# A change to a kernel

A Trainium2 kernel in raw Bass. Each change is traced through the code before it is run; then its result is given, and at the end why.

## The inputs

From the reference program:

~~~python
D_MODEL = 2048
BATCH = 1
SEQ = 256
DEPTH = 1
N_MIXERS = 2
N_HEADS = 16
HEAD_DIM = 128
N_KV_GROUPS = 4
HEADS_PER_GROUP = N_HEADS // N_KV_GROUPS
CMP_BLOCK = 32
CMP_STRIDE = 16
CMP_HIDDEN = 2 * HEAD_DIM
SEL_BLOCK = 64
SEL_TOPK = 16
WINDOW = 512
Q_BLOCK = 128
N_GATES = 3
KV_WIDTH = N_KV_GROUPS * HEAD_DIM
NSA_IN_COLS = N_HEADS * HEAD_DIM + 6 * KV_WIDTH + N_GATES * N_HEADS
REL_BUCKETS = 32
REL_MAX_DIST = 128
SSM_GROUP = 16
SSM_GROUPS = D_MODEL // SSM_GROUP
SSM_STATE = 64
D_FF = ((8 * D_MODEL + 2) // 3 + 255) // 256 * 256
N_NSA_LAYERS = (DEPTH + N_MIXERS - 1) // N_MIXERS
N_S5_LAYERS = DEPTH // N_MIXERS
RMS_EPS = 1e-6
NEG_INF = -1e30
FORCE_SCORE = 1e9
CHUNK = 64
MLSTM_HEADS = 8
MLSTM_WIDTH = D_MODEL
MLSTM_HEAD_DIM = MLSTM_WIDTH // MLSTM_HEADS
QK_CONV_WIDTH = 4
POOL_GROUPS = 4
POOL_WIDTH = D_MODEL // 2
POOL_GROUP_DIM = POOL_WIDTH // POOL_GROUPS
POOL_WINDOWS = (2, 4, 8, 16)
_drawn_inputs = setup_inputs
def setup_inputs(seed=0):
    out = dict(first_inputs(seed))
    for name, value in second_inputs(seed + 1).items():
        if name != "x":
            out[name + "_2"] = value
    return out
def setup_inputs(seed=0):
    import zlib
    import numpy as np
    out = dict(_drawn_inputs(seed))
    spreads = {}
    factors = {'mix_norm_g': 3.259,
     'cmp_pos_k': 7.917,
     'mlstm_i_bias_2': 64.0,
     'qk_conv_b_2': 8.0,
     'mlstm_norm_w_2': 3.088,
     'ffn_norm_g': 4.253,
     'cmp_pos_v': 2.715}
    for name, (base, spread) in spreads.items():
        noise = np.random.default_rng([zlib.crc32(name.encode()), seed]).standard_normal(out[name].shape)
        drawn = base * np.exp(spread * noise) if base else spread * noise
        out[name] = jnp.asarray(drawn.astype(out[name].dtype))
    for name, factor in factors.items():
        out[name] = (out[name] * factor).astype(out[name].dtype)
    return out
~~~

## The kernel

This version passes the check below. Parts that the changes do not touch are left out, as marked.

~~~python
import math
from contextlib import ExitStack, contextmanager
import numpy as np
import concourse.bass as bass
from concourse import mybir
F32 = mybir.dt.float32
F32R = mybir.dt.float32r
ACT = mybir.ActivationFunctionType
ALU = mybir.AluOpType
P = 128
S = 256
D = 2048
TT = S // P
KT = D // P
# ... lines 15 to 25 left out
EPS = 1e-6
NEG = -1e30
BLK, FT = 512, 4
HB, HT = BLK // 2, FT // 2
CC = 1024
NB = KT // 2
ND = FKT // 2
RING = 4
# ... lines 34 to 36 left out
NMG = 3 * NB + NB // 2
# ... lines 38 to 41 left out
C_OUT = C_Q + 4 * NB
# ... lines 43 to 45 left out
C_MG = C_ML + 1 + 4 * NML
C_WO = C_MG + 4 * NMG
CHUNKS = C_WO + 4 * NB
NARROW = (C_G1, C_ML + NB)
B_KV, B_G1, B_VC, B_Q = 0, 8, 9, 13
B_OUT = B_Q + 2 * GROUPS
B_UP = B_OUT + 6
B_DOWN = B_UP + 4 * NUP
B_ML = B_DOWN + 8
B_MG = B_ML + 1 + 4 * 12
B_WO = B_MG + 4 * 8
NO_CROSS_Q, NO_CROSS_UP, NO_CROSS_ML = 2, 8, 16
LOW = 64
TRI = P + S
KC = 16
K1 = KC + S
O_SEL, O_CMP, O_WIN = 0, TRI, TRI + 32
PCOLS = O_WIN + TRI
# ... lines 64 to 70 stand in the diff
def real(gi, n):
    return n < HPG and (not isinstance(gi, int) or gi * HPG + n >= 0)
class Pos:
    def __init__(self, base, i=0, n=0):
        if isinstance(i, int):
            base, i, n = base + i * n, 0, 0
        assert n % RING == 0
        self.base, self.i, self.n = base, i, n
    def at(self, j):
        return self.base + j if self.n == 0 else self.i * self.n + (self.base + j)
    def slot(self, j):
        return (self.base + j) % RING
    def lap(self, j):
        lap = (self.base + j) // RING
        return lap if self.n == 0 else self.i * (self.n // RING) + lap
    def exists(self, j):
        return self.n != 0 or self.base + j < CHUNKS
    def after_first_lap(self, j):
        return self.n != 0 or self.base + j >= RING
class Chain:
    def __init__(self, engine, done):
        self.engine, self.done, self.start, self.k, self.i, self.per = engine, done, 0, 0, 0, 0
    def link(self, instruction):
        self.k += 1
        instruction.then_inc(self.done, 1)
        base = self.start + self.k
        self.engine.wait_ge(self.done, base if isinstance(self.i, int) else self.i * self.per + base)
# ... lines 98 to 106 left out
def program(nc, d):
    ctx = ExitStack()
    def sb(name, shape, dt=F32, scope=ctx):
        return scope.enter_context(nc.sbuf_tensor(name, shape, dt))
    def sem(name):
        return ctx.enter_context(nc.semaphore(name))
    raw = [sb(f"raw{n}", [P, CC]) for n in range(RING)]
    w_hl = [sb(f"w_hl{n}", [P, 2, CC], F32R) for n in range(RING)]
    x_hl = sb("x_hl", [P, KT, 2, S], F32R)
# ... lines 116 to 127 stand in the diff
        v_sw = sb("v_sw", [P, 2, TT, GROUPS * DH], scope=s1)
        bias = sb("bias", [P, HEADS, S + TT * NC], scope=s1)
        gate = sb("gate", [P, HEADS, 3, TT], scope=s1)
        g_sig = sb("g_sig", [3 * HEADS, S], scope=s1)
        q_t = sb("q_t", [P, HPG, S], scope=s1)
# ... lines 133 to 163 left out
    with ExitStack() as s3:
# ... lines 165 to 167 left out
        with ExitStack() as s3a:
# ... lines 169 to 186 left out
            dec = sq[:, 0:3, :].rearrange("p a b -> p (a b)").rearrange("p (n c) -> p n c", n=2)
            hn = cq[:, :, 3:S + 3]
        with ExitStack() as s3b:
            m_hl = sb("m_hl", [P, KT, 2, S], F32R, scope=s3b)
            m_a = sb("m_a", [P, FT, S], scope=s3b)
# ... lines 192 to 199 stand in the diff
    g_row = vm[0:MH, 1, P:P + S]
    sets = [ctx.enter_context(nc.psum_tensor(f"set{n}", [P, 2 * BLK], F32)) for n in range(2)]
    m_01 = ctx.enter_context(nc.psum_tensor("misc01", [P, 2 * BLK], F32))
    m = [m_01[:, 0:BLK], m_01[:, BLK:2 * BLK]] + [ctx.enter_context(nc.psum_tensor(f"misc{n}", [P, BLK], F32)) for n in (2, 3)]
    u_dram = nc.dram_tensor("u_dram", [HEADS, 2 * S], F32, kind="Internal").ap()
    raw_ready = [sem(f"raw_ready{n}") for n in range(RING)]
    hi_ready, lo_ready = sem("hi_ready"), sem("lo_ready")
    chunks_done = sem("chunks_done")
    taken = sem("taken")
    crossed = sem("crossed")
    x_in = [sem(f"x_in{n}") for n in range(4)]
    hi_half = sem("hi_half")
    gains_in, rel_in, small_in = sem("gains_in"), sem("rel_in"), sem("small_in")
    consts, ones_ready = sem("consts"), sem("ones_ready")
    dve_own, act_own, pool_own = sem("dve_own"), sem("act_own"), sem("pool_own")
    xh_ready, x_ready = sem("xh_ready"), sem("x_ready")
    sq_ready, stats_ready, stats_sum = sem("sq_ready"), sem("stats_ready"), sem("stats_sum")
    var_ready, rms_ready = sem("var_ready"), sem("rms_ready")
    rel_done, u_ready, u_out, bias_in = sem("rel_done"), sem("u_ready"), sem("u_out"), sem("bias_in")
    gates_sig, gates_done, gates_ready = sem("gates_sig"), sem("gates_done"), sem("gates_ready")
    blk_in_ready, blk_h_ready, blk_ready = sem("blk_in_ready"), sem("blk_h_ready"), sem("blk_ready")
    hid_ready, hid_done, hid_copied, kvc_sum, kvc_ready = sem("hid_ready"), sem("hid_done"), sem("hid_copied"), sem("kvc_sum"), sem("kvc_ready")
    vg_ready, bg_in = sem("vg_ready"), sem("bg_in")
    scores_done, masked, exps_done = sem("scores_done"), sem("masked"), sem("exps_done")
    share_ready, probs_ready = sem("share_ready"), sem("probs_ready")
    pt_done, pt_ready, o_done, o_ready = sem("pt_done"), sem("pt_ready"), sem("o_done"), sem("o_ready")
    up_sig, up_prod, fh_ready, f_ready = sem("up_sig"), sem("up_prod"), sem("fh_ready"), sem("f_ready")
    cur_in, cur_free, decay_in = sem("cur_in"), sem("cur_free"), sem("decay_in")
    first_normed, gates_normed = sem("first_normed"), sem("gates_normed")
    z_sig, pool_done, pool_ready, mix_done = sem("z_sig"), sem("pool_done"), sem("pool_ready"), sem("mix_done")
    yb_made, ybh_ready, yb_ready = sem("yb_made"), sem("ybh_ready"), sem("yb_ready")
    conv_ready, conv_sig, qkv_ready = sem("conv_ready"), sem("conv_sig"), sem("qkv_ready")
    gt_done, g2_pre, g2_log, g2_f, f_done, g_ready, g_row_done, g_row_ready, g_bc_done, decay_arg, decay_ready = (
        sem("gt_done"), sem("g2_pre"), sem("g2_log"), sem("g2_f"), sem("f_done"), sem("g_ready"), sem("g_row_done"),
        sem("g_row_ready"), sem("g_bc_done"), sem("decay_arg"), sem("decay_ready"))
    ms_done, mp_ready, mpt_done, mpt_ready = sem("ms_done"), sem("mp_ready"), sem("mpt_done"), sem("mpt_ready")
    mh_sum = sem("mh_sum")
    mh_done, mh_ready, mh_sq, mn_done = sem("mh_done"), sem("mh_ready"), sem("mh_sq"), sem("mn_done")
    dec_ready = sem("dec_ready")
    mn_var, mn_root, o_sig, zg_sig = sem("mn_var"), sem("mn_root"), sem("o_sig"), sem("zg_sig")
# ... lines 240 to 247 stand in the diff
        both = sets[unit % 2][:, :].rearrange("p (f m s) -> p f m s", f=HT, m=2)
        return both[:, :, 0, :], both[:, :, 1, :]
    def row(n):
        return rms[:, n, 0:S]
    def rows(n, count=FT):
        return row(n).unsqueeze(1).to_broadcast([P, count, S])
    def col(n, t):
        return rms[:, n, S + t:S + t + 1]
    def flat(ap):
        return ap.rearrange("p a b -> p (a b)")
    def parts(at, j):
        w, whole = w_hl[at.slot(j)], raw[at.slot(j)][:, :]
        if at.n == 0 and at.at(j) in NARROW:
            both = w[:, :, :].rearrange("p a c -> p (a c)").rearrange("p (k a c) -> p k a c", k=KT, a=2)
# ... lines 262 to 267 stand in the diff
        unit = B_ML + 1 + 2 * b
        return Pos(C_ML + 1 + b * NB, i, NML), (unit + 12 * i if isinstance(i, int) else i * 12 + unit)
    def ml_set(i, b):
        return (B_ML + (0 if isinstance(i, int) and i == 0 and b == 0 else 1)) % 2
    @block.sync
    def _(sp):
        def load(c, slot):
            sp.dma_start(raw[slot][:, :], d["weights"][c]).then_inc(raw_ready[slot], 16)
        def load_x(n):
            sp.dma_start(h[:, 4 * n:4 * n + 4, :], d["x"][:, 4 * n:4 * n + 4, :]).then_inc(x_in[n], 16)
# ... lines 278 to 284 left out
        for n in range(RING):
            sp.wait_ge(lo_ready, n + 1)
# ... lines 287 to 289 left out
        with sp.Fori(2, CHUNKS // RING) as i:
            for n in range(RING):
                sp.wait_ge(lo_ready, i * RING + (n - RING + 1))
                load(i * RING + n, n)
# ... lines 294 to 303 stand in the diff
        g = nc.gpsimd
        for dst, name in ((rel[0:BUCKETS, :], "rel"), (ohd[:, :], "ohd")):
            pool.dma_start(dst, d[name]).then_inc(rel_in, 16)
        own.link(g.memset(rel[BUCKETS:BUCKETS + 1, :], 1.0))
        own.link(g.memset(ident[:, :], 0.0))
        g.affine_select(out=ident[:, :], in_=ident[:, :], compare_op=ALU.not_equal, fill=1.0, base=0,
                        pattern=[[-1, P]], channel_multiplier=1).then_inc(consts, 1)
        pool.wait_ge(chunks_done, 2)
# ... lines 312 to 323 left out
        def load_bias(gi):
            pool.dma_start(bias_g[:, :, :], bias[:, bass.ds(gi * HPG, HPG), :]).then_inc(bg_in, 16)
# ... lines 326 to 347 left out
        with pool.Fori(1, GROUPS - 1) as gi:
            group(gi)
        group(GROUPS - 1, last_group=True)
        pool.wait_ge(chunks_done, C_ML)
        for dst, name in ((sel, "sel"), (causal, "causal"), (tri, "tri"), (g_bias[:, :], "g_bias")):
            pool.dma_start(dst, d[name]).then_inc(decay_in, 16)
        pool.dma_start(cur[:, :], d["cur"][0]).then_inc(cur_in, 16)
        pool.wait_ge(decay_ready, MH // 2)
        g.tensor_copy(dec[:, :, :], decay[:, 0:2, :]).then_inc(dec_ready, 1)
        with pool.Fori(1, 4) as i:
# ... lines 358 to 368 stand in the diff
        a = nc.scalar.activation
        def split(at, j):
            if not at.exists(j):
                return
            act.wait_ge(raw_ready[at.slot(j)], (at.lap(j) + 1) * 16)
            if at.after_first_lap(j):
                act.wait_ge(chunks_done, at.at(j) - (RING - 1))
            high, _, whole = parts(at, j)
            a(high, whole, ACT.Copy).then_inc(hi_ready, 1)
        def take_cross(done, unit, src, dst):
            act.wait_ge(chunks_done, done)
            if not isinstance(unit, int) or unit > 0:
                act.wait_ge(taken, unit)
            a(dst, src, ACT.Copy).then_inc(crossed, 1)
        def splits(at, count, extras=None, unit=None, the_set=0):
            for j in range(count):
                split(at, j + AHEAD)
                if unit is not None and j == count // 2:
                    take_cross(at.at(j), unit, sums(the_set)[1], cross[:, :, :])
                if extras and j in extras:
                    extras[j]()
            if unit is not None:
                take_cross(at.at(count), unit + 1, sums(the_set + 1)[1], cross[:, :, :])
        def operand(kt, n):
            gain = gain2[:, kt] if n is None else gains[:, n, kt]
            a(x_hl[:, kt, 0, :], h[:, kt, :], ACT.Copy, scale=gain).then_inc(xh_ready, 1)
        def root(n, count):
            act.wait_ge(var_ready, count)
            a(rms[:, n, :], rtmp[:, :], ACT.Sqrt).then_inc(rms_ready, 1)
        def square(dst, src, free, scale=1.0):
            if free is not None:
                act.wait_ge(stats_ready, free)
            return a(dst, src, ACT.Square, scale=scale)
        act.dma_start(gains[:, :, :], d["gains"]).then_inc(gains_in, 16)
# ... lines 403 to 414 left out
        a(w_hl[0][:, 0, 0:BLK], raw[0][:, 0:BLK], ACT.Copy).then_inc(hi_half, 1)
        operand(bass.ds(2, 1), MIX)
        operand(bass.ds(3, 1), MIX)
        a(w_hl[0][:, 0, BLK:], raw[0][:, BLK:], ACT.Copy).then_inc(hi_ready, 1)
# ... lines 419 to 421 left out
        def square_x(n):
            square(x_sq[n], h[:, 4 * n:4 * n + 4, :], None).then_inc(sq_ready, 1)
# ... lines 424 to 428 left out
        for n in range(2):
            def blk_high(n=n):
                act.wait_ge(blk_in_ready, 2 * n + 2)
                a(blk_hl[:, n, :, 0:GROUPS * NC], blk_in[:, :, :, :].rearrange("p l g c -> p l (g c)"),
                  ACT.Copy).then_inc(blk_h_ready, 1)
# ... lines 434 to 446 left out
        def exps(gi, n):
            act.wait_ge(masked, gi * HPG + (n + 1))
            pr = prob[n % 2]
            for b, t, lo, w in ((1, 0, O_SEL, P), (1, 1, O_SEL + P, S), (0, 0, O_CMP, NC),
                                (0, 1, O_CMP + 16, NC), (2, 0, O_WIN, P), (2, 1, O_WIN + P, S)):
                last = a(pr[:, lo:lo + w], pr[:, lo:lo + w], ACT.Exp, bias=ntop[:, b, t:t + 1],
                         accum_out=total[n % 2][:, b, t:t + 1])
# ... lines 454 to 489 left out
        def up(i, first):
# ... lines 491 to 495 left out
            a(f_hl[:, bass.ds(i * FT, FT), 0, :], f_b[:, :, :], ACT.Copy).then_inc(fh_ready, 1)
# ... lines 497 to 499 left out
        for i in range(2):
            for b in range(2):
# ... lines 502 to 506 left out
                square(sq[:, :, :], h[:, bass.ds(i * (2 * FT) + b * FT, FT), :], free).then_inc(sq_ready, 1)
# ... lines 508 to 510 left out
                last.then_inc(sq_ready, 1)
# ... lines 512 to 514 left out
        def ya_high(i):
            act.wait_ge(ya_made, i + 1)
            a(ya_hl[:, bass.ds(i * FT, FT), 0, :], hn, ACT.Copy).then_inc(yah_ready, 1)
        def mlstm(i, first):
# ... lines 519 to 533 left out
            def yb_high():
                act.wait_ge(yb_made, i + 1)
                a(yb_hl[:, bass.ds(i * 2, 2), 0, :], t2[:, 2:4, :], ACT.Copy).then_inc(ybh_ready, 1)
# ... lines 537 to 539 left out
            def decays(pair):
                act.wait_ge(decay_arg, 1)
                for k in (2 * pair, 2 * pair + 1):
                    for t in range(TT):
                        part = decay[:, k, t * P:(t + 1) * P + t * P]
# ... lines 545 to 553 left out
            def take_pmt(n):
                act.wait_ge(mpt_done, i * 2 + (n + 1))
                a(pm_t[:, :], m[1][:, 0:TRI], ACT.Copy).then_inc(mpt_ready, 1)
            def square_heads(n):
                act.wait_ge(mh_ready, i * 2 + (n + 1))
                a(t2[:, 2 * n:2 * n + 2, :], hn[:, 2 * n:2 * n + 2, :], ACT.Square).then_inc(mh_sq, 1)
            def head_root(n):
                act.wait_ge(mn_var, i * 2 + (n + 1))
                a(stat[:, n, :], stat[:, n, :], ACT.Sqrt).then_inc(mn_root, 1)
# ... lines 563 to 568 left out
        with act.Fori(1, 4) as i:
            mlstm(i, False)
        def merge(i, extras=None):
# ... lines 572 to 576 left out
            a(m_b[:, :, :], m_b[:, :, :], ACT.Sigmoid).then_inc(gb_sig, 1)
            splits(Pos(C_MG + 2 * NB, i, NMG), NB, None, i * 8 + (B_MG + 4), B_MG)
            splits(Pos(C_MG + 3 * NB, i, NMG), NB // 2, None, i * 8 + (B_MG + 6), B_MG)
            act.wait_ge(mg_made, i + 1)
            a(m_hl[:, bass.ds(i * FT, FT), 0, :], m_t[:, :, :], ACT.Copy).then_inc(mh2_ready, 1)
# ... lines 582 to 604 stand in the diff
        v = nc.vector
        tt, stt = v.tensor_tensor, v.scalar_tensor_tensor
        def split(at, j):
            if not at.exists(j):
                return
            dve.wait_ge(hi_ready, at.at(j) + 1)
            high, low, whole = parts(at, j)
            tt(low, whole, high.bitcast(F32), ALU.subtract).then_inc(lo_ready, 1)
        def splits(at, count, extras=None, urgent=None, half=None):
            for j in range(count):
                if urgent and j in urgent:
                    urgent[j]()
                split(at, j + AHEAD)
                if half and j == count // 2:
                    dve.wait_ge(chunks_done, at.at(count // 2))
                    half()
                if extras and j in extras:
                    extras[j]()
            dve.wait_ge(chunks_done, at.at(count))
        def psum(number):
            return sets[number % 2][:, :].rearrange("p (f s) -> p f s", f=FT)
        def summed(dst, unit, the_set, no_cross):
            dve.wait_ge(crossed, unit + (1 - no_cross))
            return tt(dst, sums(the_set)[0], cross[:, :, :], ALU.add)
        def halves(dst):
            return [dst[:, h * HT:(h + 1) * HT, :] for h in range(2)]
        def operand(kt, n, count):
            gain = gain2[:, kt] if n is None else gains[:, n, kt]
            dve.wait_ge(xh_ready, count)
            stt(x_hl[:, kt, 1, :], h[:, kt, :], gain, x_hl[:, kt, 0, :].bitcast(F32),
                ALU.mult, ALU.subtract).then_inc(x_ready, 1)
        def variance(count, bank=0, width=S + TT):
            dve.wait_ge(stats_sum, count)
            own.link(v.tensor_scalar(rtmp[:, 0:width], m[bank][:, 0:width], 1.0 / D, EPS, ALU.mult, ALU.add))
            v.reciprocal(rtmp[:, 0:width], rtmp[:, 0:width]).then_inc(var_ready, 1)
        v.memset(ones[:, :], 1.0).then_inc(ones_ready, 1)
# ... lines 641 to 650 left out
        tt(w_hl[0][:, 1, BLK:], raw[0][:, BLK:], w_hl[0][:, 0, BLK:].bitcast(F32), ALU.subtract).then_inc(lo_ready, 1)
# ... lines 652 to 655 left out
        def add_x_squares(dst, src, count):
            dve.wait_ge(sq_ready, count)
            own.link(tt(x_sq[dst], x_sq[dst], x_sq[src], ALU.add))
        def add_squares(src, k, count, first):
            dve.wait_ge(sq_ready, count)
            own.link(tt(src[:, 0:2, :], src[:, 0:2, :], src[:, 2:4, :], ALU.add))
            if first:
                last = tt(stat[:, k, :], src[:, 0, :], src[:, 1, :], ALU.add)
            else:
                own.link(tt(src[:, 0, :], src[:, 0, :], src[:, 1, :], ALU.add))
                last = tt(stat[:, k, :], stat[:, k, :], src[:, 0, :], ALU.add)
            last.then_inc(stats_ready, 1)
        def take(unit, the_set, no_cross, dst, norm, scale=None):
            own.link(summed(dst, unit, the_set, no_cross))
            if scale is None:
                tt(dst, dst, rows(norm, HT), ALU.mult).then_inc(taken, 1)
            else:
                stt(dst, dst, scale, rows(norm, HT), ALU.mult, ALU.mult).then_inc(taken, 1)
        def take_block(at, unit, the_set, no_cross, dst, norm, scale=None, free=None, **steps):
# ... lines 675 to 681 left out
        def take_tokens(number, dsts, norm, width=BLK):
# ... lines 683 to 689 left out
        def first_half():
            dve.wait_ge(u_out, 16)
            summed(kv_c[:, 0, 0:HT, :], B_KV, B_KV, 0).then_inc(taken, 1)
# ... lines 693 to 695 left out
        def low_sums():
            dve.wait_ge(chunks_done, NB - 1)
# ... lines 698 to 712 left out
        for n in range(2):
# ... lines 714 to 726 left out
            def take_keys(half, n=n):
                unit = B_KV + 4 + 2 * n + half
# ... lines 729 to 800 left out
        def take_head(gi, n):
            head = gi * HPG + n
            dve.wait_ge(o_done, head + 1)
            halves = "p (t s) -> p t s"
# ... lines 805 to 832 left out
        def out_block(n):
            kts = bass.ds(n * FT, FT)
# ... lines 835 to 842 left out
        for n, extras in ((2, {0: lambda: out_block(1), 1: lambda: out_operands(1, B_OUT + 2), 2: h_squares(0), 5: h_squares(1)}),
                          (3, {1: lambda: out_operands(2, B_OUT + 4), 5: h_squares(2)})):
            unit = B_OUT + 2 * n - 2
            splits(Pos(C_OUT + n * NB), NB, extras,
                   half=lambda n=n, unit=unit: add_to_h(unit, bass.ds(n * FT, HT)))
            add_to_h(unit + 1, bass.ds(n * FT + HT, HT))
        out_operands(3, B_OUT + 6)
        def up(i, first):
# ... lines 851 to 866 left out
            kts = bass.ds(i * FT, FT)
# ... lines 868 to 873 left out
        for j in range(4):
            unit = B_DOWN + 2 * j
            splits(Pos(C_DOWN + j * ND), ND, final_squares(j - 1) if j else None,
                   half=lambda unit=unit, j=j: add_to_h(unit, bass.ds(j * FT, HT)))
# ... lines 878 to 893 left out
        def ya_low(i):
            dve.wait_ge(yah_ready, i + 1)
            kts = bass.ds(i * FT, FT)
            tt(ya_hl[:, kts, 1, :], hn, ya_hl[:, kts, 0, :].bitcast(F32), ALU.subtract).then_inc(ya_ready, 1)
        def mlstm(i, first):
# ... lines 899 to 917 left out
            else:
# ... lines 919 to 921 left out
                splits(at, NB, {0: lambda: zg_times_z(i - 1), 1: lambda: zg_times_sigmoid(i - 1), 3: lambda: ya_low(i - 1)},
                       half=take_u)
# ... lines 924 to 945 left out
            def arguments(pair):
                dve.wait_ge(g_bc_done, pair + 1)
                for k in (2 * pair, 2 * pair + 1):
                    src = m[pair][:, (k % 2) * S:(k % 2) * S + S]
                    for t in range(TT):
                        part = slice(t * P, (t + 1) * P + t * P)
# ... lines 952 to 971 left out
            def yb_low():
                dve.wait_ge(ybh_ready, i + 1)
                kts = bass.ds(i * 2, 2)
# ... lines 975 to 1019 left out
            def head_probs(n):
# ... lines 1021 to 1025 left out
                for t in range(TT):
                    part = slice(t * P, (t + 1) * P + t * P)
# ... lines 1028 to 1033 left out
                for t in range(TT):
                    part = slice(t * P, (t + 1) * P + t * P)
# ... lines 1036 to 1040 left out
            def head_sum(n):
                dve.wait_ge(mh_sq, i * 2 + (n + 1))
                tt(t2[:, 2 * n, :], t2[:, 2 * n, :], t2[:, 2 * n + 1, :], ALU.add).then_inc(mh_sum, 1)
            def head_var(n):
                dve.wait_ge(mn_done, i * 2 + (n + 1))
                own.link(v.tensor_scalar(stat[:, n, :], m[3][:, 0:S], 1.0 / MD, EPS, ALU.mult, ALU.add))
                v.reciprocal(stat[:, n, :], stat[:, n, :]).then_inc(mn_var, 1)
# ... lines 1048 to 1065 left out
            splits(ml_block(i, 5)[0], NB,
                   {0: lambda: head_sum(0), 2: lambda: head_out(1), 3: lambda: head_var(0), 4: lambda: head_sum(1),
                    5: lambda: head_norm(0), 6: lambda: head_var(1), 7: together(lambda: head_norm(1), gate_out)},
                   half=lambda: take_z(0))
# ... lines 1070 to 1074 left out
        def merge(i, extras=None):
# ... lines 1076 to 1084 left out
            splits(Pos(C_MG + 2 * NB, i, NMG), NB, half=lambda: first_gated(B_MG + 4, m_a, ga_sig))
            gated(B_MG + 4, m_a, 1)
            splits(Pos(C_MG + 3 * NB, i, NMG), NB // 2, half=lambda: first_gated(B_MG + 6, m_b, gb_sig))
            gated(B_MG + 6, m_b, 1)
            dve.wait_ge(taken, i * 8 + (B_MG + 8))
            tt(m_t[:, :, :], m_a[:, :, :], m_b[:, :, :], ALU.add).then_inc(mg_made, 1)
            dve.wait_ge(mh2_ready, i + 1)
            kts = bass.ds(i * FT, FT)
            tt(m_hl[:, kts, 1, :], m_t[:, :, :], m_hl[:, kts, 0, :].bitcast(F32), ALU.subtract).then_inc(m_ready, 1)
# ... lines 1094 to 1117 stand in the diff
        def await_set(number):
            if isinstance(number, int):
                if number > 1:
                    pe.wait_ge(taken, number - 1)
            else:
                pe.wait_ge(taken, number - 1)
        def block_features(at, j, out, hl, kts, first):
            pe.wait_ge(lo_ready, at.at(j) + 1)
            w = w_hl[at.slot(j)]
            for k, kt in enumerate(kts):
                for f in range(FT):
                    c = slice(k * BLK + f * P, k * BLK + (f + 1) * P)
                    o = out[:, f * S:(f + 1) * S]
                    starts = first and k == 0 and f % 2 == 0
                    mm(o, w[:, 0, c], hl[:, kt, 0, :], start=starts, stop=False, skip_group_check=True)
                    mm(o, w[:, 0, c], hl[:, kt, 1, :], start=False, stop=False, skip_group_check=True)
                    last = mm(o, w[:, 1, c], hl[:, kt, 0, :], start=False, stop=True, skip_group_check=True)
            return last
        def block_tokens(at, j, out, hl, kts, first):
            pe.wait_ge(lo_ready, at.at(j) + 1)
            w = w_hl[at.slot(j)]
            for k, kt in enumerate(kts):
                for t in range(TT):
                    o = out[:, t * BLK:(t + 1) * BLK]
                    c = slice(k * BLK, (k + 1) * BLK)
                    x = slice(t * P, (t + 1) * P)
# ... lines 1144 to 1149 stand in the diff
            tiles = [(k, kt, f) for k, kt in enumerate(kts) for f in range(HT)]
            def high():
                for k, kt, f in tiles:
                    c = slice(k * HB + f * P, k * HB + (f + 1) * P)
                    last = mm(out[:, f * 2 * S:(f + 1) * 2 * S], w[:, 0, c], hl[:, kt, :, :], start=first and k == 0, stop=low_first,
                              skip_group_check=True)
                return last
            def low():
                pe.wait_ge(lo_ready, at.at(j) + 1)
                for k, kt, f in tiles:
                    c = slice(k * HB + f * P, k * HB + (f + 1) * P)
                    last = mm(out[:, f * 2 * S + S:(f + 1) * 2 * S], w[:, 1, c], hl[:, kt, 0, :], start=False,
                              stop=not low_first, skip_group_check=True)
# ... lines 1163 to 1168 left out
        def unit_tokens(at, j, out, hl, kts, first, low_first):
            w = w_hl[at.slot(j)]
            tiles = [(k, kt, t) for k, kt in enumerate(kts) for t in range(TT)]
            pe.wait_ge(lo_ready, at.at(j) + 1)
# ... lines 1173 to 1187 left out
        def chunk(at, j, wait, emit):
            pe.wait_ge(hi_ready, at.at(j) + 1)
            if wait:
                pe.wait_ge(*wait)
            emit().then_inc(chunks_done, 1)
        def unit(at, j0, number, the_set, n, ready, hl, emit, steps, first_wait=None):
# ... lines 1194 to 1197 left out
            for j in range(n):
                kts = range(4 * j, 4 * j + 4)
# ... lines 1200 to 1203 left out
        def gemm(at, number, the_set, n=NB, ready=None, hl=x_hl, emit=(unit_features, unit_features), steps=None,
                 first_wait=None):
            for half in range(2):
                unit(at, half * (n // 2), number + half, the_set + half, n // 2, ready if half == 0 else None, hl,
                     emit[half], steps, first_wait if half == 0 else None)
        def narrow(at, out):
            pe.wait_ge(lo_ready, at.at(0) + 1)
            w = w_hl[at.slot(0)][:, :, :].rearrange("p a c -> p (a c)")
            for kt in range(KT):
                last = mm(out[:, 0:2 * S], w[:, kt * 2 * LOW:(kt + 1) * 2 * LOW], x_hl[:, kt, :, :], start=kt == 0, stop=kt == KT - 1,
                          skip_group_check=True)
            last.then_inc(chunks_done, 1)
# ... lines 1216 to 1220 left out
        def relative():
            pe.wait_ge(rel_in, 32)
            pe.wait_ge(consts, 1)
            mm(m[3][0:HEADS, :], rel[:, :], ohd[:, :], start=True, stop=True).then_inc(rel_done, 1)
        def stats(k, bank, count):
            pe.wait_ge(stats_ready, count)
# ... lines 1227 to 1229 left out
            last.then_inc(stats_sum, 1)
        def first_chunk(j):
# ... lines 1232 to 1244 left out
            for k, kt, f in tiles:
                c = slice(k * HB + f * P, k * HB + (f + 1) * P)
                last = mm(out[:, f * 2 * S + S:(f + 1) * 2 * S], w[:, 1, c], x_hl[:, kt, 0, :], start=False, stop=True,
                          skip_group_check=True)
# ... lines 1249 to 1263 left out
        def compression(at, j, out, n, kts):
            pe.wait_ge(lo_ready, at.at(j) + 1)
            w = w_hl[at.slot(j)]
            for k, kt in enumerate(kts):
                last = mm(out, blk_hl[:, n, kt, :], w[:, :, k * CH:(k + 1) * CH], start=kt == 0, stop=kt == CB - 1,
                          skip_group_check=True)
# ... lines 1270 to 1347 left out
        gemm(Pos(C_Q), B_Q, B_Q, steps={2: hidden, 4: compressed}, first_wait=B_VC + 1)
# ... lines 1349 to 1354 left out
        at, slot = Pos(C_OUT), 0
        for block_no, j0, count in ((0, 0, 6), (1, 0, 6), (0, 6, 2), (1, 6, 2)):
            for j in range(j0, j0 + count):
                kts = (2 * j, 2 * j + 1)
# ... lines 1359 to 1374 left out
        with pe.Fori(0, 2) as i:
            for b in range(2):
                gemm(Pos(C_DOWN + b * ND, i, 2 * ND), i * 4 + (B_DOWN + 2 * b), B_DOWN, n=ND, hl=f_hl,
                     ready=(lambda kt: (f_ready, kt // FT + 1)) if b == 0 else None)
        def mlstm(i, first):
# ... lines 1380 to 1383 left out
            gemm(at, number, ml_set(i, 0), emit=(unit_tokens, unit_features),
                 ready=operand_ready(2 * KT) if first else None, steps={5: norms} if first else None)
# ... lines 1386 to 1419 left out
            def forget_sums():
# ... lines 1421 to 1423 left out
                mm(m[3][:, MH:2 * MH], tri, g_t[:, 0, 1, :], start=False, stop=True).then_inc(f_done, 1)
# ... lines 1425 to 1472 left out
            def head_squares(n):
# ... lines 1474 to 1476 left out
                mm(m[3][:, 0:S], ones[:, :], t2[:, 2 * n, :], start=True, stop=True).then_inc(mn_done, 1)
            gemm(ml_block(i, 4)[0], ml_block(i, 4)[1], ml_set(i, 4),
                 steps={1: lambda: head_scores(0), 3: lambda: head_transposes(0), 4: lambda: head_values(0),
                        5: lambda: head_scores(1), 7: lambda: head_transposes(1)})
            gemm(ml_block(i, 5)[0], ml_block(i, 5)[1], ml_set(i, 5),
# ... lines 1482 to 1485 left out
        with pe.Fori(0, 4) as i:
            gemm(Pos(C_MG, i, NMG), i * 8 + B_MG, B_MG)
            gemm(Pos(C_MG + NB, i, NMG), i * 8 + (B_MG + 2), B_MG)
            gemm(Pos(C_MG + 2 * NB, i, NMG), i * 8 + (B_MG + 4), B_MG, hl=ya_hl,
# ... lines 1490 to 1505 stand in the diff
    if n < exact:
        return n
    large = np.log(np.float32(n) / np.float32(exact)) / np.float32(math.log(MAX_DIST / exact))
    return min(exact + int(np.float32(large) * np.float32(BUCKETS - exact)), BUCKETS - 1)
def shape_constants():
# ... lines 1511 to 1516 left out
    t = np.arange(S).reshape(TT, P).T
# ... lines 1518 to 1534 left out
def blocks(w):
    k, n = w.shape
    return w.reshape(k // (2 * P), 2, P, n // BLK, BLK).transpose(3, 0, 2, 1, 4).reshape(n // BLK, k // (2 * P), P, CC)
def halves(w):
    k, n = w.shape
    return w.reshape(k // (4 * P), 4, P, n // BLK, 2, HB).transpose(3, 4, 0, 2, 1, 5).reshape(n // BLK, k // (2 * P), P, CC)
def lay_out(a):
    def vec(x):
        return x.reshape(-1, P).T
# ... lines 1544 to 1546 left out
    part = [w_in[:, kvw + n * k_width:kvw + (n + 1) * k_width] for n in range(6)]
    first = halves(part[0])[0].reshape(2, NB // 2, P, CC).transpose(1, 0, 2, 3).reshape(NB, P, CC)
    stream = [first] + [halves(part[n])[0] for n in (1, 2, 4)]
# ... lines 1550 to 1556 left out
        stream.append(np.stack([blocks(part[n])[0], compress], axis=1).reshape(2 * NB, P, CC))
# ... lines 1558 to 1566 left out
    at = 0
    cols = {}
    for name, width in (("q", D), ("k", D), ("v", D), ("o", D), ("z", D), ("gates", 2 * MH), ("u", len(POOLS) * PG),
                        ("zb", len(POOLS) * PG), ("ga", D), ("gb", D)):
        cols[name] = w2[:, at:at + width]
        at += width
    big = {n: halves(cols[n]) for n in ("q", "k", "v", "o", "z", "ga", "gb")}
    for i in range(4):
        uz = np.concatenate([cols["u"][:, i * PG:(i + 1) * PG], cols["zb"][:, i * PG:(i + 1) * PG]], axis=1)
        stream.append(halves(uz)[0])
        if i == 0:
            stream.append(gate_chunk(cols["gates"]))
        stream += [big[n][i] for n in ("q", "k", "v", "o", "z")]
# ... lines 1580 to 1586 stand in the diff
    cur = np.concatenate([
        conv.transpose(2, 4, 1, 3, 0).reshape(4, P, 2 * FT * 5),
        a["mlstm_norm_w_2"][0].reshape(4, FT, P).transpose(0, 2, 1),
        a["pool_scale_2"][0].reshape(4, 2, P).transpose(0, 2, 1),
        a["pool_w_2"][0].reshape(4, 2, P, PG).transpose(0, 2, 1, 3).reshape(4, P, 2 * PG),
        band.reshape(4, TT, P, S).transpose(0, 2, 1, 3).reshape(4, P, TT * S),
    ], axis=2)
    return {
# ... lines 1595 to 1601 stand in the diff
        "g_bias": np.broadcast_to(np.concatenate([a["mlstm_i_bias_2"][0], a["mlstm_f_bias_2"][0]]), (P, 2 * MH)),
        "cur": cur,
        **constants,
    }
def kernel(**inputs):
    import concourse.bacc as bacc
    from concourse.bass_utils import run_bass_kernel_spmd
# ... lines 1609 to 1615 stand in the diff
~~~

## The check

Each version is built for the chip and then run in the instruction-level simulator with its race detector on. The run must end, and the outputs must be finite and agree with the reference within bounds. A version can fail by a data race, a semaphore race, a deadlock, NaN or inf, wrong values, a read of memory that it has not written, or a refusal by the build. The simulator fills memory that was never written with NaN and refuses most reads of bytes that still belong to an earlier tile. The race detector takes semaphore waits and drains, with what follows from them, as order. Queue order serves between TensorE's matmuls and transposes, except in the row-tile case below; on another engine it does not order a compute instruction's write after an earlier compute instruction's read, whatever the distance. It also counts as data races, when nothing orders them, two engines on one PSUM bank and 32-partition quadrant, reads included; two matmuls from different row tiles of one tiling mode into one bank and quadrant; and two Pool instructions in which different Q7 cores both read or both write the same 16 partitions, the cores being counted from each operand's start partition. A wait on an engine's compute instruction covers its earlier compute instructions. Most reads of SBUF or PSUM bytes last written under another tensor's name are refused, padding included.

## Change 1, to the kernel above

~~~diff
--- before.py
+++ after.py
@@ -64,7 +64,7 @@
 Q_CONV, K_CONV, N_W, P_SC, P_W = 0, 20, 40, 44, 46
 P_BAND = P_W + TT * PG
 CUR = P_BAND + TT * S
-MIX, FFN, FINAL, PRE, POST = range(5)
+MIX, FFN, FINAL, PRE = range(4)
 WARM_UP = 14
 ATT_SLOTS = 12
 ML_LINKS = 32
@@ -116,12 +116,12 @@
     h = sb("h", [P, KT, S])
     ident = sb("ident", [P, P])
     ones = sb("ones", [P, P])
-    gains = sb("gains", [P, 5, KT])
+    gains = sb("gains", [P, 4, KT])
     gain2 = sb("gain2", [P, KT])
     stat = sb("stat", [P, 2, S])
     sq = sb("sq", [P, FT, S])
     cross = sb("cross", [P, HT, S])
-    rms = sb("rms", [P, 5, S + TT])
+    rms = sb("rms", [P, 4, S + TT])
     rtmp = sb("rtmp", [P, S + TT])
     with ExitStack() as s1:
         k_all = sb("k_all", [P, GROUPS, KC + 2 * S], scope=s1)
@@ -192,8 +192,13 @@
             m_b = sb("m_b", [P, FT, S], scope=s3b)
             m_t = sb("m_t", [P, FT, S], scope=s3b)
     with ExitStack() as s4:
-        out_t = sb("out_t", [P, KT, S], scope=s4)
-        y_t = sb("y_t", [P, KT, S], scope=s4)
+        y_t = sb("y_t", [P, TT, D], scope=s4)
+        h_t = sb("h_t", [P, TT, 2, BLK], scope=s4)
+        post_row = sb("post_row", [P, D], scope=s4)
+        post_sq = sb("post_sq", [P, TT, 4], scope=s4)
+        post_part = sb("post_part", [P, TT], scope=s4)
+        post_var = sb("post_var", [P, TT], scope=s4)
+        post = sb("post", [P, TT], scope=s4)
     sel = oz[0:MH, :, :].rearrange("p a b -> p (a b)")
     causal = vm[:, 0, 0:TRI]
     tri = vm[:, 1, 0:P]
@@ -240,8 +245,10 @@
     ya_made, yah_ready, ya_ready = sem("ya_made"), sem("yah_ready"), sem("ya_ready")
     ga_sig, gb_sig, mg_made, mh2_ready, m_ready = (
         sem("ga_sig"), sem("gb_sig"), sem("mg_made"), sem("mh2_ready"), sem("m_ready"))
+    post_in, half_out, out_taken, out_squared = sem("post_in"), sem("half_out"), sem("out_taken"), sem("out_squared")
+    first_out_ready, ht_done, ht_taken = sem("first_out_ready"), sem("ht_done"), sem("ht_taken")
+    post_var_ready, post_ready, y_scaled = sem("post_var_ready"), sem("post_ready"), sem("y_scaled")
     y_ready, y2_ready, y_out = sem("y_ready"), sem("y2_ready"), sem("y_out")
-    out_sq, y_scaled = sem("out_sq"), sem("y_scaled")
     k_flat = k_all[:, :, :].rearrange("p g k -> p (g k)")
     x_sq = [sq[:, :, :], q_t[:, :, :]] + [k_flat[:, n * FT * S:(n + 1) * FT * S].rearrange("p (a s) -> p a s", s=S) for n in range(2)]
     def sums(unit):
@@ -262,6 +269,8 @@
             return both[:, :, 0, :], both[:, :, 1, :], whole.rearrange("p (k c) -> p k c", k=KT)
         return w[:, 0, :], w[:, 1, :], whole
     block = ctx.enter_context(nc.Block())
+    def piece(tile, t, q):
+        return tile[:, t, q * BLK:(q + 1) * BLK]
     def ml_block(i, b):
         if isinstance(i, int) and i == 0 and b == 0:
             return Pos(C_ML), B_ML
@@ -294,10 +303,11 @@
         for c in range(CHUNKS // RING * RING, CHUNKS):
             sp.wait_ge(lo_ready, c - RING + 1)
             load(c, c % RING)
-        for n, ready, count in ((0, y_ready, 1), (1, y_ready, 2), (2, y2_ready, 1), (3, y_ready, 3)):
+        for t, q, ready, count in ((0, 0, y_ready, 1), (0, 1, y_ready, 2), (0, 2, y2_ready, 1), (1, 0, y_ready, 3),
+                                   (0, 3, y2_ready, 2), (1, 1, y_ready, 4), (1, 3, y2_ready, 3), (1, 2, y_ready, 5)):
             sp.wait_ge(ready, count)
-            sp.dma_start(d["out"][:, 4 * n:4 * n + 4, :], y_t[:, 4 * n:4 * n + 4, :]).then_inc(y_out, 16)
-        sp.wait_ge(y_out, 64)
+            sp.dma_start(piece(d["out"], t, q), piece(y_t, t, q)).then_inc(y_out, 16)
+        sp.wait_ge(y_out, 8 * 16)
     @block.gpsimd
     def _(pool):
         own = Chain(pool, pool_own)
@@ -358,11 +368,11 @@
             pool.wait_ge(cur_free, i)
             g.tensor_copy(dec[:, :, :], decay[:, bass.ds(i * 2, 2), :]).then_inc(dec_ready, 1)
             pool.dma_start(cur[:, :], d["cur"][i]).then_inc(cur_in, 16)
-        pool.wait_ge(rms_ready, 5)
-        pool.wait_ge(y_scaled, 3)
-        part = y_t[:, 2 * FT:3 * FT, :]
-        own.link(g.tensor_tensor(part, part, rows(POST), ALU.mult))
-        g.tensor_tensor(part, part, h[:, 2 * FT:3 * FT, :], ALU.add).then_inc(y2_ready, 1)
+        pool.wait_ge(chunks_done, C_WO)
+        pool.dma_start(post_row[:, :], bass.AP(tensor=d["post"].tensor, offset=0, ap=[[0, P], [1, D]])).then_inc(post_in, 16)
+        for n, (t, q) in enumerate(((0, 2), (0, 3), (1, 3))):
+            pool.wait_ge(y_scaled, n + 1)
+            g.tensor_tensor(piece(y_t, t, q), piece(y_t, t, q), h_t[:, t, q - 2, :], ALU.add).then_inc(y2_ready, 1)
     @block.scalar
     def _(act):
         own = Chain(act, act_own)
@@ -582,23 +592,45 @@
         merge(0, {0: lambda: zg_sigmoid(3), 2: lambda: ya_high(3)})
         with act.Fori(1, 4) as i:
             merge(i)
-        def scale_y(n):
-            act.wait_ge(taken, B_WO + 2 * n + 2)
-            for kt in range(n * FT, (n + 1) * FT):
-                last = a(y_t[:, kt, :], out_t[:, kt, :], ACT.Copy, scale=gains[:, POST, kt:kt + 1])
-            last.then_inc(y_scaled, 1)
-        def square_out(n):
-            act.wait_ge(taken, B_WO + 2 * n + 2)
-            square(sq[:, :, :], out_t[:, n * FT:(n + 1) * FT, :], n + 13).then_inc(sq_ready, 1)
-        for n in range(4):
-            splits(Pos(C_WO + n * NB), NB, {2: lambda n=n: scale_y(n - 1), 1: lambda n=n: square_out(n - 1)} if n else None,
-                   B_WO + 2 * n, B_WO)
-        act.wait_ge(stats_ready, 16)
-        for k in range(2):
-            act.wait_ge(taken, B_WO + 7 + k)
-            a(sq[:, 2 * k:2 * k + 2, :], out_t[:, 3 * FT + 2 * k:3 * FT + 2 * k + 2, :], ACT.Square).then_inc(out_sq, 1)
-        root(POST, 5)
-        scale_y(3)
+        def take_rows(n):
+            act.wait_ge(ht_done, n + 1)
+            for t in range(TT):
+                last = a(h_t[:, t, n, :], m[2 * t + n][:, :], ACT.Copy)
+            last.then_inc(ht_taken, 1)
+        def square_out(n, t):
+            if n < 3:
+                act.wait_ge(chunks_done, C_WO + (n + 1) * NB)
+            elif t == 0:
+                act.wait_ge(half_out, 1)
+            else:
+                act.wait_ge(chunks_done, CHUNKS)
+            if n > 0:
+                act.wait_ge(out_squared, 2 * n + t - 1)
+            a(flat(sq[:, 2 * t:2 * t + 2, :]), sets[(B_WO + n) % 2][:, t * BLK:(t + 1) * BLK], ACT.Square,
+              accum_out=post_sq[:, t, n:n + 1]).then_inc(out_squared, 1)
+        def scale_out(t, q):
+            a(piece(y_t, t, q), piece(y_t, t, q), ACT.Copy, scale=post[:, t:t + 1]).then_inc(y_scaled, 1)
+        def post_root(t):
+            act.wait_ge(post_var_ready, t + 1)
+            a(post[:, t:t + 1], post_var[:, t:t + 1], ACT.Sqrt).then_inc(post_ready, 1)
+        def squares_out(n):
+            return {t: lambda t=t: square_out(n, t) for t in range(TT)}
+        splits(Pos(C_WO), NB, {4: lambda: take_rows(0), 6: lambda: take_rows(1)})
+        splits(Pos(C_WO + NB), NB, squares_out(0))
+        splits(Pos(C_WO + 2 * NB), NB, squares_out(1))
+        splits(Pos(C_WO + 3 * NB), NB, squares_out(2) | {2: lambda: a(stat[:, 0, 0:1], ones[:, 0:1], ACT.Sqrt)})
+        square_out(3, 0)
+        post_root(0)
+        square_out(3, 1)
+        act.wait_ge(post_ready, 1)
+        act.wait_ge(out_taken, 5)
+        scale_out(0, 2)
+        act.wait_ge(out_taken, 7)
+        scale_out(0, 3)
+        post_root(1)
+        act.wait_ge(post_ready, 2)
+        act.wait_ge(out_taken, 8)
+        scale_out(1, 3)
     @block.vector
     def _(dve):
         own = Chain(dve, dve_own)
@@ -1094,24 +1126,47 @@
         merge(0, {0: lambda: zg_times_z(3), 1: lambda: zg_times_sigmoid(3), 3: lambda: ya_low(3)})
         with own.loop(1, 4, 8) as i:
             merge(i)
-        def out_taken(n, half):
-            kt = n * FT + half * HT
-            unit = B_WO + 2 * n + half
-            summed(out_t[:, kt:kt + HT, :], unit, unit, NO_CROSS_ML).then_inc(taken, 1)
-        def first_layer_out(kt):
-            stt(h[:, kt, :], h[:, kt, :], gains[:, FINAL, kt:kt + 1], row(FINAL), ALU.mult, ALU.mult)
-        for n in range(4):
-            splits(Pos(C_WO + n * NB), NB, {j: lambda kt=n * FT + j: first_layer_out(kt) for j in range(FT)} |
-                   ({5: lambda n=n: add_squares(sq, 0, 16 + n, n == 1)} if n else {}),
-                   half=lambda n=n: out_taken(n, 0))
-            out_taken(n, 1)
-        variance(5, width=S)
-        dve.wait_ge(rms_ready, 5)
-        for n in (0, 1, 3):
-            dve.wait_ge(y_scaled, n + 1)
-            part = y_t[:, n * FT:(n + 1) * FT, :]
-            own.link(tt(part, part, rows(POST), ALU.mult))
-            tt(part, part, h[:, n * FT:(n + 1) * FT, :], ALU.add).then_inc(y_ready, 1)
+        def first_layer_out(j):
+            for kt in (2 * j + KT // 2, 2 * j + KT // 2 + 1):
+                kt %= KT
+                last = stt(h[:, kt, :], h[:, kt, :], gains[:, FINAL, kt:kt + 1], row(FINAL), ALU.mult, ALU.mult)
+            last.then_inc(first_out_ready, 1)
+        def take_out(n, t):
+            dve.wait_ge(out_squared, 2 * n + t + 1)
+            tt(piece(y_t, t, n), sets[(B_WO + n) % 2][:, t * BLK:(t + 1) * BLK], post_row[:, n * BLK:(n + 1) * BLK],
+               ALU.mult).then_inc(out_taken, 1)
+        def takes_out(n):
+            return {t: lambda t=t: take_out(n, t) for t in range(TT)}
+        def first_squares():
+            dve.wait_ge(out_squared, 6)
+            own.link(v.tensor_reduce(post_part[:, :], post_sq[:, :, 0:3], mybir.AxisListType.X, ALU.add))
+            own.link(v.tensor_scalar(post_part[:, :], post_part[:, :], 1.0 / D, EPS, ALU.mult, ALU.add))
+        def post_variance(t):
+            dve.wait_ge(out_squared, 7 + t)
+            own.link(stt(post_var[:, t:t + 1], post_sq[:, t, 3:4], 1.0 / D, post_part[:, t:t + 1], ALU.mult, ALU.add))
+            v.reciprocal(post_var[:, t:t + 1], post_var[:, t:t + 1]).then_inc(post_var_ready, 1)
+        def finish(t, q, rows):
+            stt(piece(y_t, t, q), piece(y_t, t, q), post[:, t:t + 1], rows, ALU.mult, ALU.add).then_inc(y_ready, 1)
+        splits(Pos(C_WO), NB, {j: lambda j=j: first_layer_out(j) for j in range(NB)})
+        dve.wait_ge(post_in, 16)
+        splits(Pos(C_WO + NB), NB, takes_out(0))
+        splits(Pos(C_WO + 2 * NB), NB, takes_out(1))
+        splits(Pos(C_WO + 3 * NB), NB - 1, takes_out(2) | {3: first_squares})
+        post_variance(0)
+        take_out(3, 0)
+        dve.wait_ge(ht_done, 4)
+        dve.wait_ge(post_ready, 1)
+        finish(0, 0, m[0][:, :])
+        post_variance(1)
+        dve.wait_ge(chunks_done, CHUNKS)
+        take_out(3, 1)
+        finish(0, 1, m[1][:, :])
+        dve.wait_ge(post_ready, 2)
+        dve.wait_ge(out_taken, 2 * 4)
+        finish(1, 0, m[2][:, :])
+        finish(1, 1, m[3][:, :])
+        dve.wait_ge(ht_taken, 2)
+        finish(1, 2, h_t[:, 1, 0, :])
     @block.tensor
     def _(pe):
         mm = nc.tensor.matmul
@@ -1144,6 +1199,20 @@
                     mm(o, hl[:, kt, 0, x], w[:, 0, c], start=first and k == 0, stop=False, skip_group_check=True)
                     mm(o, hl[:, kt, 0, x], w[:, 1, c], start=False, stop=False, skip_group_check=True)
                     last = mm(o, hl[:, kt, 1, x], w[:, 0, c], start=False, stop=True, skip_group_check=True)
+            return last
+        def block_tokens_apart(at, j, out, hl, kts):
+            pe.wait_ge(lo_ready, at.at(j) + 1)
+            w = w_hl[at.slot(j)]
+            for t in range(TT):
+                for k, kt in enumerate(kts):
+                    o = out[:, t * BLK:(t + 1) * BLK]
+                    c = slice(k * BLK, (k + 1) * BLK)
+                    x = slice(t * P, (t + 1) * P)
+                    mm(o, hl[:, kt, 0, x], w[:, 0, c], start=False, stop=False, skip_group_check=True)
+                    mm(o, hl[:, kt, 0, x], w[:, 1, c], start=False, stop=False, skip_group_check=True)
+                    last = mm(o, hl[:, kt, 1, x], w[:, 0, c], start=False, stop=True, skip_group_check=True)
+                if t == 0:
+                    last.then_inc(half_out, 1)
             return last
         def unit_features(at, j, out, hl, kts, first, low_first):
             w = w_hl[at.slot(j)]
@@ -1490,16 +1559,31 @@
                  ready=lambda kt: (ya_ready, kt // FT + 1))
             gemm(Pos(C_MG + 3 * NB, i, NMG), i * 8 + (B_MG + 6), B_MG, n=NB // 2, hl=yb_hl,
                  ready=lambda kt: (yb_ready, kt // 2 + 1))
-        with pe.Fori(0, 2) as i:
-            for b in range(2):
-                gemm(Pos(C_WO + b * NB, i, 2 * NB), i * 4 + (B_WO + 2 * b), B_WO, hl=m_hl,
-                     ready=(lambda kt: (m_ready, kt // FT + 1)) if b == 0 else None)
-        pe.wait_ge(stats_ready, 16)
-        mm(m[0][:, 0:S], ones[:, :], stat[:, 0, :], start=True, stop=False)
-        for f in range(FT):
-            pe.wait_ge(out_sq, f // 2 + 1)
-            last = mm(m[0][:, 0:S], ones[:, :], sq[:, f, :], start=False, stop=f == FT - 1)
-        last.then_inc(stats_sum, 1)
+        def rows_by_tokens(n):
+            pe.wait_ge(first_out_ready, 2 * n + 2)
+            if n >= 2:
+                pe.wait_ge(ht_taken, n - 1)
+            for t in range(TT):
+                for f in range(FT):
+                    kt = (n * FT + f + KT // 2) % KT
+                    last = nc.tensor.transpose(m[2 * t + n % 2][:, f * P:(f + 1) * P], h[:, kt, t * P:(t + 1) * P], ident[:, :])
+            last.then_inc(ht_done, 1)
+        for n in range(4):
+            if n < 2:
+                pe.wait_ge(taken, B_WO - 1 + n)
+            else:
+                pe.wait_ge(out_taken, 2 * n - 2)
+                pe.wait_ge(out_squared, 2 * n - 2)
+            at, out = Pos(C_WO + n * NB), sets[(B_WO + n) % 2]
+            for j in range(NB):
+                kts = (2 * j, 2 * j + 1)
+                wait = (m_ready, kts[1] // FT + 1) if n == 0 else None
+                if n == 3 and j == NB - 1:
+                    chunk(at, j, wait, lambda: block_tokens_apart(at, j, out, m_hl, kts))
+                else:
+                    chunk(at, j, wait, lambda: block_tokens(at, j, out, m_hl, kts, j == 0))
+                if n * NB + j in (3, 5, 7, 9):
+                    rows_by_tokens((n * NB + j - 3) // 2)
     ctx.close()
 def bucket(n):
     exact = BUCKETS // 2
@@ -1580,7 +1664,7 @@
     pa, pb = halves(a["w_proj_mlstm_2"][0]), halves(a["w_proj_pool_2"][0])
     for i in range(4):
         stream += [big["ga"][i], big["gb"][i], pa[i], pb[i]]
-    stream += list(halves(a["w_out_2"][0]))
+    stream += list(blocks(a["w_out_2"][0]))
     constants, band = shape_constants()
     conv_w, conv_b = a["qk_conv_w_2"][0], a["qk_conv_b_2"][0]
     conv = np.concatenate([conv_w, conv_b[None]], axis=0).reshape(5, 2, 4, FT, P)
@@ -1595,7 +1679,8 @@
         "x": a["x"][0].T.reshape(KT, P, S).transpose(1, 0, 2),
         "weights": np.concatenate(stream, axis=0),
         "gains": np.stack([vec(a["mix_norm_g"][0]), vec(a["ffn_norm_g"][0]), vec(a["final_norm_g"]),
-                           vec(a["norm_pre_w_2"][0]), vec(a["norm_post_w_2"][0])], axis=1),
+                           vec(a["norm_pre_w_2"][0])], axis=1),
+        "post": a["norm_post_w_2"][0].reshape(1, D),
         "rel": a["rel_bias"],
         "w2": np.stack([a["cmp_w2_k"][0].reshape(2, P, DH), a["cmp_w2_v"][0].reshape(2, P, DH)]).transpose(2, 0, 1, 3),
         "pos": np.stack([a["cmp_pos_k"][0].T, a["cmp_pos_v"][0].T], axis=1),
@@ -1609,7 +1694,7 @@
     nc = bacc.Bacc("TRN2", target_bir_lowering=False, num_devices=1)
     arrays = {f"in_{k}": np.ascontiguousarray(v) for k, v in lay_out({k: np.asarray(v) for k, v in inputs.items()}).items()}
     d = {k[3:]: nc.dram_tensor(k, v.shape, mybir.dt.from_np(v.dtype), kind="ExternalInput").ap() for k, v in arrays.items()}
-    d["out"] = nc.dram_tensor("out", (P, KT, S), F32, kind="ExternalOutput").ap()
+    d["out"] = nc.dram_tensor("out", (P, TT, D), F32, kind="ExternalOutput").ap()
     program(nc, d)
     r = run_bass_kernel_spmd(nc, [arrays], core_ids=[0])
-    return r.results[0]["out"].transpose(1, 0, 2).reshape(D, S).T.reshape(1, S, D)
+    return r.results[0]["out"].transpose(1, 0, 2).reshape(1, S, D)
~~~

### Trace

1. Hunks in order.
- Constants: `POST` removed; `gains` and `rms` shrink to 4 rows.
- s4: `y_t` becomes [P, TT, D]; new `h_t`, `post_row`, `post_sq`, `post_part`, `post_var`, `post`; `out_t` gone. This scope follows s3, so it can share bytes with `m_hl`, `m_a`, `m_b`, `m_t` and other s3 tensors.
- Semaphores: `post_in`, `half_out`, `out_taken`, `out_squared`, `first_out_ready`, `ht_done`, `ht_taken`, `post_var_ready`, `post_ready` added; `out_sq` removed.
- `piece` helper: 512-column slices.
- SP: eight stores waiting on `y_ready` and `y2_ready`.
- Pool: broadcast DMA into `post_row` after `chunks_done >= C_WO`; three adds with `h_t`.
- ACT: `take_rows` (m banks to `h_t`), `square_out` (`sets` to `sq`, `post_sq`), a spare Sqrt into `stat`, `post_root`, `scale_out`.
- DVE: `first_layer_out` in pairs, `take_out` (`sets` to `y_t`), `first_squares`, `post_variance`, `finish`.
- PE: `block_tokens_apart`, `rows_by_tokens` (transposes into m[0..3]), token-major output matmul.
- Host: `blocks` for `w_out_2`, `post` input, output shape.

2. Space and aliasing in s4. Bytes per partition: `y_t` 16384, `h_t` 8192, `post_row` 8192, small tensors about 56; total about 32.8 KB, against 32768 before. Growth is small. Offsets from the scope base: `y_t` 0–16K, `h_t` 16–24K, `post_row` 24–32K. The question: do these overlap `m_hl` (32768 bytes), which the output matmul reads until the last chunk? In s3, tensors of lines 165–167 come before s3b; those lines are left out. The names `ya_hl` (32768 bytes, 16 kts × 2 × 256 × 4) and `yb_hl` (8 kts, 16384 bytes) are used in both mlstm and merge, so they must live in s3 outside s3a and s3b. In the passing code `out_t` at the base was written while `m_hl` was still read, and `y_t` up to 28K too, so the first 28K is not `m_hl`. The small tensors at 32K onward fall on s3 tensors there, consistent with the end of `ya_hl` and with `yb_hl`, last read by PE before chunk `C_WO`. Exact order rests on unseen lines.

3. `post_row` DMA waits `chunks_done >= C_WO`: PE's merge reads of `ya_hl` are complete. The writes of `ya_hl` by ACT and DVE precede `ya_ready`, which PE waited on. DVE's `ya_low` read also precedes `ya_ready`. Ordered. DVE waits `post_in` 16 before `take_out`.

4. PSUM `sets` reuse. Merge trip 3 uses units B_MG+24..31 with sets B_MG, B_MG+1 alternating; B_WO = B_MG+32, same parity. n=0 writes set B_WO%2 after `taken >= B_WO-1`, meaning unit B_WO-2 taken: same set. n=1 waits `taken >= B_WO`. n=2 waits `out_taken` 2 and `out_squared` 2 (n=0 both halves); n=3 waits 4. Closed. `take_out` waits `out_squared >= 2n+t+1`, so ACT has finished that bank before DVE reads it; the other t is another bank. At n=3, t=0: `half_out` fires after all bank-0 matmuls; PE then writes bank 1 only. `start` comes on j=0, k=0 per bank. Correct.

5. Transposes. `rows_by_tokens(n)` at chunks 3, 5, 7, 9 for n=0..3 waits `first_out_ready >= 2n+2`. `first_layer_out(j)` scales kts 8+2j, 9+2j mod 16; n=0 needs kts 8–11 (j=0,1), n=2 needs kts 0–3 (j=4,5). Match. n=0 writes m[0], m[2]; n=1 m[1], m[3]. `take_rows(0)` copies m[0], m[2] to `h_t[:, t, 0]` = features block 2. n=2 waits `ht_taken` 1, n=3 waits 2. Final: m[0]=(t0,q0), m[1]=(t0,q1), m[2]=(t1,q0), m[3]=(t1,q1), as `finish` uses. Earlier readers of the m banks were in mlstm, behind waits on DVE and ACT that PE has since taken (`m_ready`, `hi_ready`). `h_t` writes follow `ht_done`, after the merge matmuls.

6. Deadlock. `AHEAD` is left out; RING=4 bounds it at 3. DVE `first_layer_out(7)` follows `split(7+AHEAD)`, needing `hi_ready` for chunk ≤10, which needs `chunks_done` ≥ 7. PE needs it after chunk 9. `rows_by_tokens(2)` after chunk 7 needs DVE j=5 (chunk ≤8, `chunks_done` ≥5) and ACT `take_rows(0)` at j=4. `take_rows(1)` at j=6 follows split of chunk ≤9, needing `chunks_done` ≥6, and `ht_done` 2 after chunk 5. No cycle. Last DVE `splits(..., NB-1)` covers chunks up to 6+AHEAD ≥ 7 if AHEAD ≥ 1, and waits CHUNKS−1. `first_squares` at j=3 waits `out_squared` 6, given at ACT j=1.

7. Same-engine hazards on ACT. `square_out(n,t)` rewrites `sq` half t after `out_squared >= 2n+t-1`, its previous writer. For n=0 there is no wait; earlier `sq` users, such as the mlstm `dec` alias, are far behind cross-engine waits. The spare Sqrt writes `stat[:, 0, 0:1]`, last read by DVE `head_norm` in mlstm, covered by later DVE waits (`mg_made`). `scale_out(0,2)` waits `post_ready` 1 and `out_taken` 5 (n=2,t=0). (0,3): 7. (1,3): `post_ready` 2, 8. Counts agree.

8. DVE tail. `take_out` order: counts 1..6, then (3,0)=7, (3,1)=8. `finish(0,0)` reads `y_t(0,0)`, written by DVE's own `take_out(0,0)`: the `own.link` in `first_squares` and `post_variance` waits on a later DVE instruction, which covers it. `finish(0,1)` likewise. `finish(1,·)` waits `out_taken` 8. `post_var` column t: linked stt, reciprocal, then ACT via `post_var_ready`. `post_variance(0)` reads `post_part` after a link. `post_sq` reads wait `out_squared` 6, 7, 8. The `Chain` after `own.loop` is left out; the passing code linked there too through `variance`, and `add_squares`, so counts resume. PSUM: `finish` takes one PSUM input; `ht_done` 4 covers the transposes; ACT's reads of m[0..3] precede them via `ht_taken`. `take_out(3,1)` after `out_squared` 8.

9. Pool adds. `y_scaled` n+1 covers `scale_out` and the earlier `take_rows` on ACT. All operands start at partition 0 in SBUF. The three adds touch different columns, each core on its own partitions. Pieces: (0,2)+`h_t[0,0]`, (0,3)+`h_t[0,1]`, (1,3)+`h_t[1,1]`; DVE does (1,2). Right blocks.

10. SP counts. `y_ready` order (0,0),(0,1),(1,0),(1,1),(1,2) = 1..5; `y2_ready` (0,2),(0,3),(1,3) = 1..3. Table matches. Each semaphore has one incrementing engine. `last.then_inc(half_out)` is the t=0 matmul; the returned `last` is t=1, so no instruction carries two increments.

11. Removed waits and values. `first_layer_out` reads `row(FINAL)` and `h` as before. `CHUNKS` unchanged: `blocks` gives 4×8 chunks. y = (out·post_row)·rsqrt(mean+EPS) + h; sqrt of the reciprocal. `accum_out` gives one sum per instruction into a distinct column, as in `exps`. `post_sq` is fully written before reads. Output reshape: token t·128+p. Correct.

12. Weighing. No printed line yields a race, cycle or wrong index. Riskiest new access: PE transposes overwriting m[0]/m[2] while ACT copies them, closed by `pe.wait_ge(ht_taken, n - 1)`; next the s4 aliasing of the small `post_*` tensors, resting on unseen allocations. The forecast is a pass.

Verdict before the run: it passes the check (chance of passing: 66 in 100).

### Result

The version passed the check. It also gave the right result on a Trainium2 chip.

## Why change 1 passed

A near version failed with a data race:

~~~text
PsumBankConflict: PSUM bank conflict (core 0): DVE READ(set0) and the earlier Activation READ(set0) both use PSUM bank 0, partitions 0-31, and nothing orders them: the earlier instruction is Activation instruction #1212 and engine DVE is only synchronized with Activation instructions through #1211.
Prior Instruction I-2614 : ACT Activation wait:S[chunks_done]>=706 out=[dt.float32@sq_set:[[1024, 128], [1, 512]], dt.float32@post_sq_set:[[8, 128], [1, 1]]] in=[dt.float32@set0_set:[[1024, 128], [1, 512]], 0, 1, 0] func=ActivationFunctionType.Square  update:S[out_squared]++1
[cut]
~~~

From that version to this one:

~~~diff
--- before.py
+++ after.py
@@ -605,5 +605,7 @@
             else:
                 act.wait_ge(chunks_done, CHUNKS)
-            a(flat(sq[:, 0:2, :]), sets[(B_WO + n) % 2][:, t * BLK:(t + 1) * BLK], ACT.Square,
+            if n > 0:
+                act.wait_ge(out_squared, 2 * n + t - 1)
+            a(flat(sq[:, 2 * t:2 * t + 2, :]), sets[(B_WO + n) % 2][:, t * BLK:(t + 1) * BLK], ACT.Square,
               accum_out=post_sq[:, t, n:n + 1]).then_inc(out_squared, 1)
         def scale_out(t, q):
@@ -619,9 +621,10 @@
         splits(Pos(C_WO + 3 * NB), NB, squares_out(2) | {2: lambda: a(stat[:, 0, 0:1], ones[:, 0:1], ACT.Sqrt)})
         square_out(3, 0)
+        post_root(0)
         square_out(3, 1)
-        post_root(0)
         act.wait_ge(post_ready, 1)
+        act.wait_ge(out_taken, 5)
+        scale_out(0, 2)
         act.wait_ge(out_taken, 7)
-        scale_out(0, 2)
         scale_out(0, 3)
         post_root(1)
@@ -1130,4 +1133,5 @@
             last.then_inc(first_out_ready, 1)
         def take_out(n, t):
+            dve.wait_ge(out_squared, 2 * n + t + 1)
             tt(piece(y_t, t, n), sets[(B_WO + n) % 2][:, t * BLK:(t + 1) * BLK], post_row[:, n * BLK:(n + 1) * BLK],
                ALU.mult).then_inc(out_taken, 1)
@@ -1149,16 +1153,15 @@
         splits(Pos(C_WO + 2 * NB), NB, takes_out(1))
         splits(Pos(C_WO + 3 * NB), NB - 1, takes_out(2) | {3: first_squares})
-        dve.wait_ge(half_out, 1)
+        post_variance(0)
         take_out(3, 0)
-        post_variance(0)
-        dve.wait_ge(chunks_done, CHUNKS)
-        take_out(3, 1)
-        post_variance(1)
-        dve.wait_ge(out_taken, 2 * 4)
         dve.wait_ge(ht_done, 4)
         dve.wait_ge(post_ready, 1)
         finish(0, 0, m[0][:, :])
+        post_variance(1)
+        dve.wait_ge(chunks_done, CHUNKS)
+        take_out(3, 1)
         finish(0, 1, m[1][:, :])
         dve.wait_ge(post_ready, 2)
+        dve.wait_ge(out_taken, 2 * 4)
         finish(1, 0, m[2][:, :])
         finish(1, 1, m[3][:, :])
~~~

The weakest point is the new token-major output stage, where each finished bank of `sets` has two readers. ACT's `square_out(n, t)` and DVE's `take_out(n, t)` both read `sets[(B_WO + n) % 2][:, t * BLK:(t + 1) * BLK]`, 512 fp32 columns, one whole bank. The rule comes from the Trainium skill, page "PSUM — Partial Sum Buffer": two engines on one bank and quadrant at once collide, reads against reads included, and colliding readers mostly get wrong data. The check counts the same as a race.

The line that keeps it right is `dve.wait_ge(out_squared, 2 * n + t + 1)` in `take_out`. `square_out(n, t)` gives increment number 2n+t+1, so the product starts only after the square of that bank has completed. Meanwhile ACT moves to the other t, another bank.

The near version lacked that wait. Its message names I-2614, the ACT Square reading `set0`, bank 0, writing `sq` and `post_sq` and raising `out_squared`, against an unordered DVE read of the same bank. The DVE instruction is cut; by the printed code it is the `tt` of `take_out` for t = 0, the only DVE read of bank 0 of `set0` in this stage. It stood behind the `chunks_done` wait that ends `splits`, a wait on PE, and behind the `hi_ready` wait of the DVE `split` just before it. That second wait covers ACT only through the `split` that ACT issues just before the Square, which fits the message's #1211 against #1212. Message and skill page agree. The near version on a chip: not run.

The trace in hindsight. Step 4 decided it: it quoted the `out_squared >= 2n+t+1` wait and saw that ACT finishes the bank before DVE reads it. Step 12 named the transposes over m[0] and m[2] as the riskiest access; the near run points to the double read of `sets`.

Resting on left-out lines: step 2 (placement of `ya_hl`, `yb_hl`, `m_hl` under the s4 tensors), step 3 (the same overlap), step 6 (`AHEAD`), step 7 (earlier users of `sq` and `stat`), step 8 (`Chain` counts after `own.loop`). The pass settles these for this run: no aliasing refusal, no race, no deadlock.

To carry over. When a change gives one PSUM result two readers on different engines, such as an ACT Square and a DVE product, check that one waits on the other's completion for each bank; both waiting on the matmul does not order them.
